# A change to a kernel

A Trainium2 kernel in Tile. Each change is traced through the code before it is run; then its result is given, and at the end why.

## The inputs

From the reference program:

~~~python
D_MODEL = 1024
BATCH = 1
SEQ = 512
DEPTH = 1
HEAD_DIM = 64
D_MIX = D_MODEL
GDN_HEADS = (D_MIX // 2) // HEAD_DIM
GDN_WIDTH = GDN_HEADS * HEAD_DIM
SWA_Q_HEADS = (D_MIX - GDN_WIDTH) // HEAD_DIM
SWA_KV_HEADS = 2
SWA_GROUP = SWA_Q_HEADS // SWA_KV_HEADS
SWA_WIDTH = SWA_Q_HEADS * HEAD_DIM
SWA_KV_WIDTH = SWA_KV_HEADS * HEAD_DIM
WINDOW = 128
CONV_WIDTH = 4
CHUNK = 64
D_FF = ((8 * D_MODEL // 3 + 255) // 256) * 256
PROJ_WIDTH = 4 * GDN_WIDTH + 2 * GDN_HEADS + SWA_WIDTH + 2 * SWA_KV_WIDTH
EPS = 1e-6
N_META = 16
N_BRANCH = 4
POOL_WINDOWS = (2, 4, 8, 16)
POOL_GROUP = 64
POOL_W = POOL_GROUP * 4
MLA_HEADS = 8
QK_NOPE = 64
QK_ROPE = 32
V_DIM = 64
Q_RANK = 256
KV_RANK = 128
ROPE_THETA = 10000.0
MLA_W = MLA_HEADS * V_DIM
Q_BLOCK = 128
CONF_W = 256
CONF_K = 31
SC_W = 256
SC_K = 3
IN_W = sum(IN_SPLITS)
_drawn_inputs = setup_inputs
def setup_inputs(seed=0):
    out = dict(first_inputs(seed))
    for name, value in second_inputs(seed + 1).items():
        if name != "x":
            out[name + "_2"] = value
    return out
def setup_inputs(seed=0):
    import zlib
    import numpy as np
    out = dict(_drawn_inputs(seed))
    spreads = {}
    factors = {'q_norm_w': 3.929,
     'k_norm_w': 4.373,
     'gate_bias_2': 8.0,
     'pool_scale_2': 19.297,
     'q_norm_g_2': 8.0,
     'kv_norm_g_2': 8.0,
     'conf_dw_b_2': 6.435,
     'conf_ln_g_2': 23.499,
     'conf_ln_b_2': 50.204,
     'sinks': 4.001}
    for name, (base, spread) in spreads.items():
        noise = np.random.default_rng([zlib.crc32(name.encode()), seed]).standard_normal(out[name].shape)
        drawn = base * np.exp(spread * noise) if base else spread * noise
        out[name] = __import__('jax').numpy.asarray(drawn.astype(out[name].dtype))
    for name, factor in factors.items():
        out[name] = (out[name] * factor).astype(out[name].dtype)
    return out
~~~

## The kernel

This version passes the check below. Parts that the changes do not touch are left out, as marked.

~~~python
from contextlib import ExitStack
import numpy as np
import concourse.bass as bass
import concourse.tile as tile
from concourse import mybir
F32 = mybir.dt.float32
F32R = mybir.dt.float32r
I32 = mybir.dt.int32
AF = mybir.ActivationFunctionType
ALU = mybir.AluOpType
AX = mybir.AxisListType
PSUM = bass.MemoryType.PSUM
SYNC = mybir.DependencyInfo(mybir.DependencyClass.Sync, mybir.DependencyReason.DATA)
P = 128
T = 512
# ... lines 16 to 27 stand in the diff
HEADS_AT = (1, 2, 3, 5, 8, 11, 13, 15)
EPS = 1e-6
NF = 22
NM = 16
TM = T + NM
Z2 = ("ckv", "cq", "ga", "a", "pv", "sc", "sx", "bg", "pg", "cg", "sg", "mg", "gl")
Z2N = (1, 2, 2, 2, 2, 2, 2, 2, 2, 2, 2, 4, 32)
NEG = -1e30
VEC = {}
# ... lines 37 to 45 left out
for _n, _w in (("ident", 128), ("negq", 128), ("tri", 128), ("negm", 128), ("lev", 128), ("dist", 256),
               ("slope", 8), ("islope", 8), ("m16", 16), ("m2", 2), ("blk", 128)):
# ... lines 48 to 51 left out
def _constants():
# ... lines 53 to 62 left out
    c[:, CST["blk"]:][:, :P] = s // 16 == t // 16
# ... lines 64 to 71 left out
def _rope():
    inv = (1.0 / (10000.0 ** (np.arange(0, 32, 2, dtype=np.float32) / np.float32(32)))).astype(np.float32)
    ang = np.arange(TM, dtype=np.float32)[None, :] * inv[:, None]
# ... lines 75 to 84 left out
def _pack(inp):
# ... lines 86 to 119 left out
    w2 = f["w_in_2"][0]
    cs = lambda o, n: [r(o + P * i, o + P * i + P) for i in range(n)]
    zt = {"ckv": cs(768, 1), "cq": cs(512, 2), "ga": cs(1696, 2), "a": cs(1440, 2), "pv": cs(0, 2),
          "sc": cs(2464, 2), "sx": cs(2720, 2), "bg": cs(2208, 2), "pg": cs(256, 2), "cg": cs(1952, 2),
          "sg": cs(2976, 2), "mg": cs(928, 4), "gl": cs(3232, 32)}
    kr = np.zeros((D, P), np.float32)
    kr[:, 64:96] = w2[:, 896:928]
    kr[:, 96:112] = w2[:, 912:928]
    kr[:, 112:128] = w2[:, 896:912]
    a["win2"] = np.concatenate([tiles(kr)] + [tiles(w2, np.concatenate(zt[n])) for n in Z2])
# ... lines 130 to 134 left out
    for n in ("pool", "mla", "conf", "sc"):
# ... lines 136 to 181 left out
def build(ctx, tc, A, out):
    nc = tc.nc
    V, S, G, E = nc.vector, nc.scalar, nc.gpsimd, nc.tensor
    scope = [ctx]
    def pool(name, bufs=1, **kw):
        return scope[0].enter_context(tc.tile_pool(name=name, bufs=bufs, **kw))
    const = pool("const")
    res = pool("res")
    wp = pool("wp")
    hm = pool("hm")
    st = pool("st")
    ps = pool("ps", space=PSUM)
# ... lines 194 to 196 left out
    def psum(stream="mm"):
        i = turns[stream] = turns.get(stream, -1) + 1
        t = banks[stream][i % len(banks[stream])]
        return ps.tile([P, 512], F32, tag=f"b{t}", name=f"ps_{stream}")
# ... lines 201 to 203 left out
    def xtile(k):
        return res.tile([P, T], F32, name=f"x{k}", tag=f"x{k}")
    xT = [xtile(k) for k in range(KD)]
    S.dma_start(out=vec, in_=A["vec"])
# ... lines 208 to 228 left out
        S.activation(out=hi[:, 0:n, :], in_=raw[:, 0:n, :], func=AF.Copy)
# ... lines 230 to 232 left out
        S.activation(out=hi, in_=src, func=AF.Copy, scale=1.0 if scale is None else scale)
# ... lines 234 to 238 left out
        S.activation(out=t, in_=t, func=AF.Copy, scale=s)
    def mm3(dst, w, wk, x, first=True, last=True):
# ... lines 241 to 247 left out
    S.activation(out=ct, in_=c0, func=AF.Tanh, scale=0.5)
    V.scalar_tensor_tensor(out=cact, in0=ct, scalar=1.0, in1=c0, op0=ALU.add, op1=ALU.mult)
    V.tensor_scalar(out=cact, in0=cact, scalar1=0.5, scalar2=None, op0=ALU.mult)
# ... lines 251 to 254 left out
        V.tensor_copy(out=cpad[:, :, 32 * e:32 * e + 1], in_=cact[:, e:KD:2].rearrange("p (k o) -> p k o", o=1))
    def together(first, last):
        tc.add_manual_dep(first.ins, last.ins.name, SYNC, reason="products side by side")
    def gemv(how, acc, views, loads=()):
# ... lines 259 to 267 left out
        pt = psum("sm")[:, 0:n]
        for k, src in enumerate(views):
            j = 32 * (k % 4)
            ins = E.matmul(pt[j:j + 32, :], cpad[:, k // 2, k % 2:k % 2 + 32], src, start=k < 4, stop=k >= 4, tile_position=(0, j))
            if k % 4 == 0:
                together(ins, loads[k // 4])
        S.activation(out=acc, in_=pt, func=AF.Copy)
    def columns(acc, c0, step, n):
        pt = psum("sm")
# ... lines 277 to 279 left out
        V.tensor_tensor(out=mod[:, sl_], in0=pt[:, 0:n],
                        in1=vec[:, VEC["b_ada"] + sl_.start:VEC["b_ada"] + sl_.stop:step], op=ALU.add)
# ... lines 282 to 285 left out
                t = gp.tile([P, 4, T], F32, tag=tag, name="ada")
                early.extend(t[:, i, :] for i in range(4))
            else:
                early.extend(gp.tile([P, T], F32, tag=tag, name="ada", bufs=n) for _ in range(n))
# ... lines 290 to 295 left out
    def adaln1(k, raws):
        views = [raws[kk // 2][0][:, kk % 2 * 2 * P:kk % 2 * 2 * P + 2 * P] for kk in range(KD)]
        acc = accp.tile([P, T], F32, tag="acc", name="acc", bufs=2)[:, 0:2 * P]
        gemv("E", acc, views, [raws[3][1]] * 2)
        columns(acc, k, 8, 2)
    def adaln2(g, how, ring):
        views, loads = [], []
        for i in range(4):
            src = A["ada2"][g, i].rearrange("p a b -> p (a b)")
            raws = ring()
            w = 2 * T // len(raws)
            for n, raw in enumerate(raws):
                ins = nc.sync.dma_start(out=raw, in_=src[:, n * w:(n + 1) * w])
                views += [raw[:, j:j + T] for j in range(0, w, T)]
            if i % 2:
                loads.append(ins)
        acc = accp.tile([P, T], F32, tag="acc", name="acc", bufs=2)
        gemv(how, acc, views, loads)
        columns(acc, 16 + 4 * g, 1, 4)
    accp = pool("accp", 2)
    def rsqrt(t, w, sfx=""):
        p_ = t.shape[0]
        yt = st.tile([P, 32], F32, tag="rsy" + sfx, name="rsy", bufs=2)
        zt = st.tile([P, 32], F32, tag="rsz" + sfx, name="rsz", bufs=2)
        y, z = yt[0:p_, 0:w], zt[0:p_, 0:w]
        V.tensor_scalar(out=y.bitcast(I32), in0=t.bitcast(I32), scalar1=1, scalar2=None, op0=ALU.logical_shift_right)
        V.tensor_scalar(out=y.bitcast(I32), in0=y.bitcast(I32), scalar1=-1.0, scalar2=float(0x5F3759DF),
                        op0=ALU.mult, op1=ALU.add)
        for it in range(3):
            V.tensor_tensor(out=z, in0=t, in1=y, op=ALU.mult)
            V.scalar_tensor_tensor(out=z, in0=z, scalar=-0.5, in1=y, op0=ALU.mult, op1=ALU.mult)
            V.scalar_tensor_tensor(out=t if it == 2 else y, in0=z, scalar=1.5, in1=y, op0=ALU.add, op1=ALU.mult)
    def work(w=T):
        return st.tile([P, TM], F32, tag="work", name="work", bufs=4)[:, 0:w]
    def rms_stat(tiles, n, width=T, scratch=work):
        acc = st.tile([P, T], F32, tag="sqacc", name="sqacc")
        S.activation(out=acc[:, 0:width], in_=tiles[0], func=AF.Square)
        for x in tiles[1:]:
            sq = scratch()
            S.activation(out=sq[:, 0:width], in_=x, func=AF.Square)
            V.tensor_tensor(out=acc[:, 0:width], in0=acc[:, 0:width], in1=sq[:, 0:width], op=ALU.add)
        nb = -(-width // P)
        pt = psum("sm")
        for b in range(nb):
            w = min(P, width - b * P)
            ins = E.matmul(pt[0:w, b:b + 1], acc[:, b * P:b * P + w], ones[:, 0:1], start=True, stop=True)
        w = min(P, width)
        rs = st.tile([P, NB], F32, tag="rs", name="rs", bufs=2)
        V.tensor_scalar(out=rs[0:w, 0:nb], in0=pt[0:w, 0:nb], scalar1=1.0 / n, scalar2=EPS, op0=ALU.mult, op1=ALU.add)
        rsqrt(rs[0:w, 0:nb], nb)
        return rs, ins
    def rms_spread(rs, width=T):
        bc = psum("g")
        for b in range(-(-width // P)):
            w = min(P, width - b * P)
            ins = E.matmul(bc[:, b * P:b * P + w], rs[0:w, b:b + 1].to_broadcast([w, P]), ident[0:w, 0:w],
                           start=True, stop=True)
        return bc, ins
    def rms_bc(tiles, n, width=T):
        return rms_spread(rms_stat(tiles, n, width)[0], width)[0]
    def modulated(xt, bc, w, sh, sc, hh, hl):
        a = st.tile([P, 1], F32, tag="a", name="a", bufs=2)
        V.scalar_tensor_tensor(out=a, in0=mod[:, sc:sc + 1], scalar=1.0, in1=w, op0=ALU.add, op1=ALU.mult)
        t1 = work()
        V.tensor_tensor(out=t1, in0=xt, in1=bc, op=ALU.mult)
        S.activation(out=t1, in_=t1, func=AF.Identity, scale=a, bias=mod[:, sh:sh + 1])
        split(t1, hh, hl)
    gp = pool("gp")
    gs = pool("gs")
    sw = pool("sw")
    early_slots()
    raws, fw = [], []
    def first_w(i):
        if i == 0:
            raw = wp.tile([P, 8, P], F32, tag="raw", name="raw", bufs=3)[:, :, 0:64]
            nc.sync.dma_start(out=raw, in_=A["gab"])
            w = sw.tile([P, 8, 64], F32R, tag="sc", name="wgab", bufs=2)
            S.activation(out=w, in_=raw, func=AF.Copy)
            V.tensor_tensor(out=w[:, :, 32:48], in0=raw[:, :, 0:16], in1=w[:, :, 0:16].bitcast(F32), op=ALU.subtract)
            return w
        if i < 2:
            return load_w(A["win"][FIRST[i] - 1], eng=(V, G)[i % 2])
        raw = load_w(A["win"][FIRST[i] - 1], split=False)
        parts = []
        if i == 2:
            t = gp.tile([P, 4, T], F32R, tag="gz", name="wfirst")
            tl = [t[:, j, :] for j in range(4)]
        else:
            tl = [sw.tile([P, T], F32R, tag=t, name="wfirst", bufs=2 if t == "pT" else 1) for t in ("ksT", "Vs", "pT", "pT")]
        for n in range(2):
            a_, b_ = tl[2 * n:2 * n + 2]
            split(raw[:, 4 * n:4 * n + 4, :].rearrange("p a b -> p (a b)"), a_, b_, eng=(V, G)[i % 2])
            parts.append((a_, b_))
        return Halves(parts[0][0], parts[1][0]), Halves(parts[0][1], parts[1][1])
    for k in range(KD):
        raws.append(ada1_load(k))
        if k == 0:
            nc.sync.dma_start(out=cst, in_=A["cst"][:, 0:NCB])
        if k % 2:
            fw.append(first_w(k // 2))
    nc.sync.dma_start(out=csta, in_=A["cst"][:, NCB:NCST])
    nc.sync.dma_start(out=rows, in_=A["rows"].to_broadcast([P, 24]))
    nc.sync.dma_start(out=metat, in_=A["metaT"])
    bc1 = rms_bc(xT, D)
    fp = [psum() for _ in FIRST]
    h = []
    for k in range(KD):
# ... lines 403 to 406 left out
        h.append((hh, hl))
        for n in range(2):
            E.matmul(fp[0][0:64, :], fw[0][:, k, :], h[k][n], start=k + n == 0, stop=k + n == KD)
        for w, pt in zip(fw[1:], fp[1:]):
            mm3(pt, w, [k], [h[k]], first=k == 0, last=k == KD - 1)
    started = dict(zip(FIRST, fp))
    def spare_w(i):
        raw = load_w(A["win"][i - 1], split=False)
        parts = []
        for n in range(2):
            a_, b_ = [gp.tile([P, T], F32R, tag="qkT", name="wfirst", bufs=8) for _ in range(2)]
            split(raw[:, 4 * n:4 * n + 4, :].rearrange("p a b -> p (a b)"), a_, b_)
            parts.append((a_, b_))
        return Halves(parts[0][0], parts[1][0]), Halves(parts[0][1], parts[1][1])
    spare = {i: spare_w(i) for i in SPARE}
    def proj(i):
        if i in started:
            return started.pop(i)
        w = spare.pop(i) if i in spare else load_w(A["win"][i - 1])
        pt = psum()
        mm3(pt, w, range(KD), h)
        return pt
    def g2k(tag, bufs=1, dt=F32):
        return gp.tile([P, T], dt, tag=tag, name=tag, bufs=bufs)
    def tr4(src, dst):
        for b in range(NB):
            E.transpose(dst[:, b * P:(b + 1) * P], src[:, b * P:(b + 1) * P], ident)
    pt = proj(0)
    gab = xtile(6)
    S.activation(out=gab[0:64, :], in_=pt[0:64, :], func=AF.Copy)
    pt = psum("sm")
# ... lines 438 to 440 left out
    sp = gs.tile([P, 8, 32], F32, name="sp")
    gsum = gs.tile([P, NB, 16], F32, name="gsum")
    S.activation(out=gsum, in_=ptv[:, :, 0:16], func=AF.Copy)
    V.tensor_tensor(out=gsum, in0=ptv[:, :, 32:48], in1=gsum, op=ALU.add)
    b8 = lambda ap: ap.rearrange("p (b h) -> p b h", b=NB)
    r8 = lambda ap: ap.rearrange("p (o h) -> p o h", o=1).to_broadcast([P, NB, 8])
    xa, mn, ea, z, z2, po, ga, beta = [sp[:, i, :] for i in range(8)]
    V.tensor_tensor(out=b8(xa), in0=gsum[:, :, 0:8], in1=r8(rows[:, 0:8]), op=ALU.add)
    S.activation(out=b8(beta), in_=gsum[:, :, 8:16], func=AF.Tanh, scale=0.5)
    V.tensor_scalar(out=beta, in0=beta, scalar1=0.5, scalar2=0.5, op0=ALU.mult, op1=ALU.add)
    V.tensor_scalar(out=mn, in0=xa, scalar1=-1.0, scalar2=None, op0=ALU.mult)
    V.tensor_tensor(out=mn, in0=mn, in1=xa, op=ALU.min)
    S.activation(out=ea, in_=mn, func=AF.Exp)
    V.tensor_scalar(out=z, in0=ea, scalar1=2.0, scalar2=None, op0=ALU.add)
    V.reciprocal(out=z, in_=z)
    V.tensor_tensor(out=z, in0=z, in1=ea, op=ALU.mult)
    V.tensor_tensor(out=z2, in0=z, in1=z, op=ALU.mult)
    V.tensor_scalar(out=po, in0=z2, scalar1=1.0 / 17, scalar2=None, op0=ALU.mult)
    for d in (15, 13, 11, 9, 7, 5, 3):
        V.scalar_tensor_tensor(out=po, in0=po, scalar=1.0 / d, in1=z2, op0=ALU.add, op1=ALU.mult)
    V.scalar_tensor_tensor(out=po, in0=po, scalar=1.0, in1=z, op0=ALU.add, op1=ALU.mult)
    V.tensor_scalar(out=xa, in0=xa, scalar1=0.0, scalar2=None, op0=ALU.max)
    V.scalar_tensor_tensor(out=po, in0=po, scalar=2.0, in1=xa, op0=ALU.mult, op1=ALU.add)
    al = gs.tile([P, 8], F32, name="al")
    S.activation(out=al, in_=rows[:, 8:16], func=AF.Exp)
    V.scalar_tensor_tensor(out=b8(ga), in0=b8(po), scalar=-1.0, in1=r8(al), op0=ALU.mult, op1=ALU.mult)
    pt = psum("sm")
    E.matmul(pt[:, 0:32], cc("tri", P), ga, start=True, stop=True)
    gcol = gs.tile([P, 32], F32, name="gcol")
    V.tensor_copy(out=gcol, in_=pt[:, 0:32])
    egc = gs.tile([P, 32], F32, name="egc")
    S.activation(out=egc, in_=gcol, func=AF.Exp)
    pt = psum("sm")
    E.matmul(pt[:, 0:32], ones.to_broadcast([P, P]), ga, start=True, stop=True)
    kdx = gs.tile([P, 32], F32, name="kdx")
    V.tensor_tensor(out=kdx, in0=pt[:, 0:32], in1=gcol, op=ALU.subtract)
    S.activation(out=kdx, in_=kdx, func=AF.Exp)
    dec = gs.tile([P, 4, 4], F32, name="dec")
    for e in range(2):
        S.activation(out=dec[64 * e:64 * e + 64, :, :].rearrange("p q b -> p b q"),
                     in_=pt[64 * e:64 * e + 64, 0:32].rearrange("p (b q e) -> p b q e", b=NB, e=2)[:, :, :, e], func=AF.Exp)
    pt = psum("sm")
    E.transpose(pt[0:32, 0:P], gcol, ident)
    grow = gs.tile([32, P], F32, name="grow")
    S.activation(out=grow, in_=pt[0:32, 0:P], func=AF.Copy)
    gdram = tc.dram_tile([32, P], F32, name="gdram")
    S.dma_start(out=gdram, in_=grow)
    Zf, Zi, qkT = {}, {}, {}
    for b in range(NB):
        for e in range(2):
            Zf[b, e] = gp.tile([P, T], F32, tag="Z", name="Z", bufs=8)
            nc.sync.dma_start(out=Zf[b, e].rearrange("p (q t) -> p q t", q=4),
                              in_=gdram.rearrange("(o b q e) t -> o b q e t", o=1, b=NB, e=2)[:, b, :, e, :].to_broadcast([P, 4, P]))
    hconv = const.tile([P, 48], F32, name="hconv")
# ... lines 495 to 500 stand in the diff
        wj = lambda j: hconv[:, ct_ * 4 + j:ct_ * 4 + j + 1]
        S.activation(out=y, in_=pt, func=AF.Copy, scale=wj(3))
        for j in (1, 2, 3):
            V.scalar_tensor_tensor(out=y[:, j:T], in0=pt[:, 0:T - j], scalar=wj(3 - j), in1=y[:, j:T],
                                   op0=ALU.mult, op1=ALU.add)
        th = xtile(6 + turn[0] % 2)
        turn[0] += 1
# ... lines 508 to 517 stand in the diff
        S.activation(out=sq, in_=pt, func=AF.Square)
        V.tensor_reduce(out=dst, in_=sq.rearrange("p (g d) -> p g d", d=64), axis=AX.X, op=ALU.add)
        V.tensor_scalar(out=dst, in0=dst, scalar1=scale, scalar2=EPS, op0=ALU.mult, op1=ALU.add)
        rsqrt(dst, 8)
    qT, kT = {}, {}
    rk = gs.tile([P, 3, NB * 8], F32, name="rk")
    rq = gs.tile([P, 3, NB * 8], F32, name="rq")
    x16 = gs.tile([P, T], F32, name="x16")
    tile_of = lambda kind, p: 1 + 6 * (p // 2) + 2 * kind + p % 2
    def head_sums(src, dst, p):
        pt = psum("g")
        tr4(src, pt)
        sq = work()
        S.activation(out=sq, in_=pt, func=AF.Square)
        V.tensor_reduce(out=dst.rearrange("p (b q e) -> p b q e", b=NB, e=2)[:, :, p, :],
                        in_=sq.rearrange("p (b e d) -> p b e d", e=2, d=64), axis=AX.X, op=ALU.add)
# ... lines 534 to 538 left out
    def key_scales():
        V.tensor_scalar(out=rk[:, 0, :], in0=rk[:, 0, :], scalar1=EPS, scalar2=None, op0=ALU.add)
        V.reciprocal(out=rk[:, 1, :], in_=rk[:, 0, :])
        V.tensor_tensor(out=rk[:, 1, :], in0=rk[:, 1, :], in1=beta, op=ALU.mult)
        V.tensor_copy(out=rk[:, 2, :], in_=rk[:, 0, :])
        rsqrt(rk[:, 2, :], 32)
        V.tensor_tensor(out=rk[:, 2, :], in0=rk[:, 2, :], in1=rk[:, 0, :], op=ALU.mult)
    def key_rows(p):
        pt = psum("g")
        for b in range(NB - 1):
            E.transpose(pt[:, b * P:(b + 1) * P], kT[p][:, b * P:(b + 1) * P], ident)
        w = (NB - 1) * P
        V.tensor_tensor(out=Kt[:, p, 0:w].rearrange("p (b e d) -> p b e d", e=2, d=64),
                        in0=pt[:, 0:w].rearrange("p (b e d) -> p b e d", e=2, d=64),
                        in1=kdx.rearrange("p (b q e o) -> p b q e o", b=NB, e=2, o=1)[:, 0:NB - 1, p, :, :]
                        .to_broadcast([P, NB - 1, 2, 64]), op=ALU.mult)
    def queries(p):
        qT[p] = g2k("qT", 4)
        conv_silu(tile_of(1, p), p, qT[p])
        head_sums(qT[p], rq[:, 0, :], p)
    def values(p):
        vT = conv_silu(tile_of(2, p), 8 + p, None)
        pt = psum("g")
        tr4(vT, pt)
        V.tensor_tensor(out=Vt[:, p, :].rearrange("p (b e d) -> p b e d", e=2, d=64),
                        in0=pt.rearrange("p (b e d) -> p b e d", e=2, d=64),
                        in1=rk[:, 2, :].rearrange("p (b q e o) -> p b q e o", b=NB, e=2, o=1)[:, :, p, :, :]
                        .to_broadcast([P, NB, 2, 64]), op=ALU.mult)
    def a3(t):
        return t.rearrange("p (b t) -> p b t", b=NB)
    def bcm(ap):
        return ap.rearrange("p (o t) -> p o t", o=1).to_broadcast([P, NB, P])
    def htile(tag):
        return hm.tile([P, TM], F32, tag=tag, name=tag)[:, 0:T]
    rot = {"n": 0}
    def tmp_tile(b):
# ... lines 575 to 577 left out
        return htile(f"l{4 + rot['n'] % 4}")
    def decay(b, e):
# ... lines 580 to 587 left out
        fill.extend(lambda q=q: part(q) for q in range(4))
    g16 = lambda t: t.rearrange("p (h r) -> p h r", r=16)
    per_head = lambda t, n=16: t.rearrange("p (h o) -> p h o", o=1).to_broadcast([P, t.shape[1], n])
    per_row = lambda t, n=32: t.rearrange("p (o r) -> p o r", o=1).to_broadcast([P, n, t.shape[1]])
    def key_products(b):
        sl_ = slice(b * P, (b + 1) * P)
        kk = []
        def part(q, e):
            if q + e == 0:
                kk.extend(psum("blk") for _ in range(2))
# ... lines 598 to 605 left out
            if q == 3:
                for g in range(4):
                    w = slice(32 * g, 32 * g + 32)
                    S.activation(out=c32[0][w, b * 8 + e:b * 8 + 8:2, :], in_=a3(at)[w, :, w], func=AF.Copy)
        fill.extend(lambda q=q, e=e: part(q, e) for e in range(2) for q in range(4))
    c32 = []
    def block_inverse():
        lo = gs.tile([P, T], F32R, tag="on", name="a16l")
        hi = gs.tile([P, T], F32R, tag="tt", name="a16h")
        av = c32[0][:, :, 0:16]
        V.tensor_scalar(out=av, in0=av, scalar1=cc("m2", 1), scalar2=None, op0=ALU.mult)
        V.scalar_tensor_tensor(out=av, in0=c32[0][:, :, 16:32], scalar=cc("m2", 1, 1), in1=av, op0=ALU.mult, op1=ALU.add)
        split(av, g16(hi), g16(lo))
        kt_ = gp.tile([P, 4, T], F32R, tag="Kt", name="sel")
        sel = [kt_[:, j, :] for j in range(4)]
        for j in range(4):
            G.tensor_tensor(out=a3(sel[j]), in0=bcm(cc("blk", P)),
                            in1=cc("m16", 16)[:, j:16:4].rearrange("p (j o) -> p j o", o=1).to_broadcast([P, 4, P]), op=ALU.mult)
        x = g16(x16)
        V.tensor_copy(out=x, in_=per_row(cc("m16", 16)))
        for j in range(15):
            n = 15 - j
            ne = n + n % 2
            pt = psum("blk")[:, 0:32 * ne]
            for i, w in enumerate((lo, hi)):
                E.matmul(pt, sel[j % 4][:, j // 4 * P:j // 4 * P + P], g16(w)[:, :, 16 - ne:16], start=i == 0, stop=i == 1)
            tmp = gs.tile([P, T], F32, tag="vn", name="tmp", bufs=2)[:, 0:32 * n].rearrange("p (h r) -> p h r", r=n)
            V.tensor_tensor(out=tmp, in0=pt.rearrange("p (h r) -> p h r", r=ne)[:, :, ne - n:ne],
                            in1=x[:, :, j:j + 1].to_broadcast([P, 32, n]), op=ALU.mult)
            V.tensor_tensor(out=x[:, :, j + 1:16], in0=x[:, :, j + 1:16], in1=tmp, op=ALU.subtract)
    def inverse(b):
# ... lines 637 to 643 stand in the diff
                for r in ends:
                    c = slice(q * P + r.start, q * P + r.stop)
                    E.matmul(dst[r, c], left[r, c], right[r, c], start=True, stop=True)
# ... lines 647 to 658 stand in the diff
        for q in range(4):
            for e in range(2):
                o = 64 * e
                E.matmul(qk[e][:, cs[q]], kT[q][o:o + 64, s], qT[q][o:o + 64, s], start=True, stop=True)
        for e in range(2):
            dt = qkT[b, e]
            V.tensor_tensor(out=dt, in0=qk[e], in1=dt, op=ALU.mult)
        yield
        for e in range(2):
            z = Zi[b, e]
            pp = psum(stream)
            products(pp, at[e], x[e])
            pj = tmp_tile(b)
            for r in ends:
                V.tensor_tensor(out=a3(pj)[r, :, r], in0=a3(pp)[r, :, r],
                                in1=bcm(cc("lev", P))[r, :, r], op=ALU.mult)
            pz = psum(stream)
            products(pz, pj, z)
            for r in ends:
                V.tensor_tensor(out=a3(z)[r, :, r], in0=a3(z)[r, :, r], in1=a3(pz)[r, :, r], op=ALU.subtract)
            V.transpose(out=x[e], in_=z)
        yield
        for e in range(2):
            z = a3(Zi[b, e])
            pp = psum(stream)
            products(pp, at[e], x[e])
            pj = blank[e]
            for o in (0, 64):
                S.activation(out=a3(pj)[o + 32:o + 64, :, o:o + 32], in_=a3(pp)[o + 32:o + 64, :, o:o + 32], func=AF.Copy)
            pz = psum(stream)
            products(pz, pj, Zi[b, e])
            for o in (0, 64):
                S.activation(out=z[o:o + 32, :, o + 32:o + 64], in_=a3(pz)[o:o + 32, :, o + 32:o + 64], func=AF.Copy, scale=-1.0)
    def state_product(dst, xT_, St, b, stream):
        d4 = dst.rearrange("p (q e d) -> p q e d", q=4, e=2)
        g4 = egc[:, b * 8:b * 8 + 8].rearrange("p (q e) -> p q e", q=4)
        for e in range(2):
            o = 64 * e
            pk = psum(stream)
# ... lines 698 to 700 left out
            V.tensor_tensor(out=d4[:, :, e, :], in0=pk[:, 0:256].rearrange("p (q d) -> p q d", q=4),
                            in1=g4[:, :, e:e + 1].to_broadcast([P, 4, 64]), op=ALU.mult)
    states = [None]
    vns = [None] * NB
    hcol = lambda t: t.rearrange("p (h o) -> p h o", o=1).to_broadcast([P, 8, 64])
    h3 = lambda t: t.rearrange("p (h d) -> p h d", h=8)
    blk = lambda t, b, hd: t[b, hd % 2][:, hd // 2 * P:hd // 2 * P + P]
    def recur(b):
        s = slice(b * P, (b + 1) * P)
        St = states[-1]
        tt = gs.tile([P, 4, P], F32, tag="tt", name="tt")
        if b:
            state_product(tt.rearrange("p q w -> p (q w)"), kT, St, b, "rec")
            V.tensor_tensor(out=tt, in0=Vt[:, :, s], in1=tt, op=ALU.subtract)
            src = tt
        else:
            src = Vt[:, :, s]
# ... lines 718 to 721 left out
        for hd in range(8):
            E.matmul(px[lo, hs(hd)], half(Zi, hd, lo, lo), src[lo, hd // 2, hs(hd % 2)], start=True, stop=True)
        x1 = work()[lo, :]
        S.activation(out=x1, in_=px[lo, :], func=AF.Copy)
        pa = psum("inv")
        for hd in range(8):
            E.matmul(pa[hi, hs(hd)], half(Zf, hd, lo, hi), x1[:, hs(hd)], start=True, stop=True)
        V.tensor_tensor(out=tt[hi], in0=src[hi], in1=pa[hi, :].rearrange("p (q w) -> p q w", q=4), op=ALU.subtract)
        for hd in range(8):
            E.matmul(px[hi, hs(hd)], half(Zi, hd, hi, hi), tt[hi, hd // 2, hs(hd % 2)], start=True, stop=True)
        vn = vns[b] = gs.tile([P, T], F32, tag="vn", name="vn", bufs=2)
        V.tensor_tensor(out=h3(vn), in0=h3(px), in1=hcol(rk[:, 1, b * 8:b * 8 + 8]), op=ALU.mult)
        if b < NB - 1:
            pS = psum("rec")
            for hd in range(8):
                o = 64 * (hd % 2)
                q = hd // 2
                E.matmul(pS[o:o + 64, q * 64:(q + 1) * 64], Kt[:, q, b * P + o:b * P + o + 64], vn[:, hd * 64:(hd + 1) * 64],
                         start=True, stop=True)
            Sn = gs.tile([P, 4, 64], F32, tag="St", name="St", bufs=3)
            psv = pS[:, 0:256].rearrange("p (q d) -> p q d", q=4)
            if b:
                V.tensor_tensor(out=Sn, in0=St, in1=dec[:, :, b:b + 1].to_broadcast([P, 4, 64]), op=ALU.mult)
# ... lines 745 to 747 left out
            states.append(Sn)
    def outputs(b):
        s = slice(b * P, (b + 1) * P)
        St, vn = states[b], vns[b]
        on = gs.tile([P, T], F32, tag="on", name="on")
# ... lines 753 to 755 left out
        for hd in range(8):
            E.matmul(po_[:, hd * 64:(hd + 1) * 64], blk(qkT, b, hd), vn[:, hd * 64:(hd + 1) * 64], start=True, stop=True)
        if b:
            V.tensor_tensor(out=on, in0=on, in1=po_, op=ALU.add)
        else:
            S.activation(out=on, in_=po_, func=AF.Copy)
        sq = work()
        S.activation(out=sq, in_=on, func=AF.Square)
        f0 = gs.tile([P, 8], F32, tag="fs", name="fs", bufs=2)
        V.tensor_reduce(out=f0, in_=h3(sq), axis=AX.X, op=ALU.add)
        V.tensor_tensor(out=f0, in0=f0, in1=rq[:, 1, b * 8:b * 8 + 8], op=ALU.mult)
        V.tensor_scalar(out=f0, in0=f0, scalar1=EPS, scalar2=None, op0=ALU.add)
        rsqrt(f0, 8, "s")
        V.tensor_tensor(out=f0, in0=f0, in1=rq[:, 2, b * 8:b * 8 + 8], op=ALU.mult)
        V.tensor_tensor(out=h3(on), in0=h3(on), in1=hcol(f0), op=ALU.mult)
        pt = psum("so")
        for q in range(4):
            E.transpose(pt[:, q * P:(q + 1) * P], on[:, q * P:(q + 1) * P], ident)
        V.tensor_tensor(out=gz[:, :, s], in0=pt.rearrange("p (q t) -> p q t", q=4), in1=gz[:, :, s], op=ALU.mult)
    def gate_z(p):
        pt = proj(13 + p)
        th = xtile(4 + p % 2)
        S.activation(out=th, in_=pt, func=AF.Tanh, scale=0.5)
        S.activation(out=gz[:, p, :], in_=pt, func=AF.Copy, scale=hgw)
# ... lines 780 to 825 stand in the diff
        k0 = (b - 1) * P if b else 0
        for jj in range(2):
            pp = [psum("swa") for _ in range(2)]
            for j in (2 * jj, 2 * jj + 1):
                f = (j % 2) * 256
                for kv in range(2):
                    o = 64 * kv
                    E.matmul(pp[kv][:, f + c0_:f + 256], qsT[j][o:o + 64, b * P:(b + 1) * P], ksT[o:o + 64, k0:(b + 1) * P],
                             start=True, stop=True)
            for kv in range(2):
                for j in (2 * jj, 2 * jj + 1):
                    f = (j % 2) * 256
                    V.scalar_tensor_tensor(out=sc[kv][:, j, c0_:256], in0=pp[kv][:, f + c0_:f + 256],
                                           scalar=rqs[:, j, b, kv:kv + 1], in1=cc("dist", 256 - c0_, c0_),
                                           op0=ALU.mult, op1=ALU.add)
        for kv in range(2):
            sm = gs.tile([P, 4, 4], F32, tag="smx", name="smx", bufs=2)
            mx, es, dn, nm = [sm[:, i, :] for i in range(4)]
            V.tensor_reduce(out=mx, in_=sc[kv][:, :, c0_:256], axis=AX.X, op=ALU.max)
            V.tensor_tensor(out=mx, in0=mx, in1=cc("slope", 4, 4 * kv), op=ALU.mult)
            V.tensor_tensor(out=mx, in0=mx, in1=rows[:, 16 + 4 * kv:20 + 4 * kv], op=ALU.max)
            V.tensor_scalar(out=nm, in0=mx, scalar1=-1.0, scalar2=None, op0=ALU.mult)
            V.tensor_tensor(out=es, in0=rows[:, 16 + 4 * kv:20 + 4 * kv], in1=mx, op=ALU.subtract)
            S.activation(out=es, in_=es, func=AF.Exp)
            for j in range(4):
                S.activation(out=sc[kv][:, j, c0_:256], in_=sc[kv][:, j, c0_:256], func=AF.Exp, scale=2.0 ** -(4 * kv + j + 1),
                             bias=nm[:, j:j + 1], accum_out=dn[:, j:j + 1])
            V.tensor_tensor(out=dn, in0=dn, in1=es, op=ALU.add)
            V.reciprocal(out=dn, in_=dn)
            for j in range(4):
                scale_by(sc[kv][:, j, c0_:256], dn[:, j:j + 1])
        return sc
    def swa_values(b, sc):
        po_ = psum("po")
        kbs = (0, 1) if b else (1,)
        for kb in kbs:
            pT = []
            for kv in range(2):
                pp = psum("swa")
                for j in range(4):
                    E.transpose(pp[:, j * P:(j + 1) * P], sc[kv][:, j, kb * P:(kb + 1) * P], ident)
                pT.append(sw.tile([P, T], F32, tag="pT", name="pT", bufs=2))
                S.activation(out=pT[kv], in_=pp, func=AF.Copy)
            for kv in range(2):
                o = 64 * kv
                c = (b - 1 + kb) * P + o
# ... lines 872 to 883 stand in the diff
                    decay(b, e)
    key_scales()
# ... lines 886 to 927 stand in the diff
    def mixed_split(c):
        for k in (4, 5, 6, 7, 0, 1, 2, 3):
            split((qsT[k - 4] if k >= 4 else gz[:, k, :])[:, c], mixed[k][0][:, c], mixed[k][1][:, c])
    def old_slots(tag):
        if tag in ("Kt", "Vt", "gz"):
            t = gp.tile([P, 4, T], F32R, tag=tag, name="kept")
            return [t[:, i, :] for i in range(4)]
        if tag == "sc":
            ts = [sw.tile([P, 4, 256], F32R, tag=tag, name="kept", bufs=2).rearrange("p a b -> p (a b)") for _ in range(2)]
            return [t[:, i * T:(i + 1) * T] for t in ts for i in range(2)]
        return [gp.tile([P, T], F32R, tag=tag, name="kept", bufs=4 if tag in ("kT", "qT") else 8) for _ in range(4)]
# ... lines 939 to 957 left out
    xT = [xtile(k) for k in range(KD)]
# ... lines 959 to 961 left out
    banks.update({"mm": (0, 1, 2, 3, 4, 5), "g": (6,), "sm": (7,), "ff": (3, 4, 5, 0)})
    a2 = st.tile([P, KD], F32, name="a2")
    V.scalar_tensor_tensor(out=a2, in0=mod[:, 32:40], scalar=1.0, in1=vec[:, VEC["norm2"]:VEC["norm2"] + KD],
# ... lines 965 to 967 left out
    def normed(c, bc):
        for k in range(KD):
            t1 = work()[:, 0:256]
            V.tensor_tensor(out=t1, in0=xT[k][:, c], in1=bc[:, 0:256], op=ALU.mult)
            S.activation(out=t1, in_=t1, func=AF.Identity, scale=a2[:, k:k + 1], bias=mod[:, 24 + k:25 + k])
            split(t1, h[k][0][:, c], h[k][1][:, c])
    def half_stat(c):
        return rms_stat([x[:, c] for x in xT], D, 256, lambda: sw.tile([P, T], F32, tag="pT", name="sq", bufs=2))
# ... lines 976 to 978 left out
    for q in range(4):
        hooks[FFN_W_AT[q]] = lambda q=q: ws_.append(kept_w(A[("wgate", "wup")[q % 2]][q // 2], ("qkT", "qT", "gz", "sc")[q]))
    hooks[STAT_AT[0]] = lambda: stat.append(half_stat(HALF[0])[0])
    hooks[STAT_AT[1]] = lambda: stat.append(rms_spread(stat[0], 256)[0])
# ... lines 983 to 990 left out
    rs, ins = half_stat(HALF[1])
    with tc.issue_after(ins.ins):
        first_half(2, HALF[0])
    bc, ins = rms_spread(rs, 256)
    with tc.issue_after(ins.ins):
# ... lines 996 to 1001 left out
    accp = pool("accp", 2)
    ff = pool("ff")
    late = [f"a{t}{j}" for j in range(NF - 8, NF) for t in "hl"]
    for j in range(NF):
        if j < 2:
            pg, pu = pts[2 * j:2 * j + 2]
        else:
            pgu = []
            for n in ("wgate", "wup"):
                w = load_w(A[n][j])
                pgu.append(psum())
# ... lines 1013 to 1015 left out
        S.activation(out=th, in_=pg, func=AF.Tanh, scale=0.5)
        fa = ff.tile([P, T], F32, tag="fa", name="fa", bufs=2)
        V.scalar_tensor_tensor(out=fa, in0=th, scalar=1.0, in1=pg, op0=ALU.add, op1=ALU.mult)
        V.tensor_tensor(out=fa, in0=fa, in1=pu, op=ALU.mult)
# ... lines 1020 to 1022 left out
        act.append((ah, al_))
# ... lines 1024 to 1026 left out
        if j in (8, 12):
            adaln2(6 + (j == 12), "V", lambda: [ff.tile([P, T], F32, tag=late.pop(), name="ada") for _ in range(2)])
    for m in range(KD):
        pt = psum()
        for c in range(3):
            n = min(8, NF - 8 * c)
            w = load_w(A["wdown"][m][:, 8 * c:8 * c + n, :], n=n)
            mm3(pt, w, range(n), act[8 * c:8 * c + n], first=c == 0, last=c == 2)
        V.scalar_tensor_tensor(out=xT[m], in0=pt, scalar=mod[:, 40 + m:41 + m], in1=xT[m], op0=ALU.mult, op1=ALU.add)
# ... lines 1036 to 1038 left out
        S.dma_start(out=xkeep[k], in_=xT[k])
    scope[0] = ExitStack()
    sb = pool("sb")
    banks.update({"mm": (0, 1, 2, 3, 4), "g": (5, 6), "sm": (7,), "sc": (4, 5), "tr": (6,), "o": (7,)})
    RL = slice(NM, TM)
    def s2k(tag, bufs=1, w=T, dt=F32):
        return sb.tile([P, w], dt, tag=tag, name=tag, bufs=bufs)
    rope = sb.tile([P, TM + P], F32, name="rope")
    S.dma_start(out=rope, in_=A["rope"])
    poolw = sb.tile([P, 2, P], F32, name="poolw")
    S.dma_start(out=poolw, in_=A["poolw"])
    u = []
    for k in range(KD):
# ... lines 1052 to 1058 left out
        u.append((uh, ul))
    rstd = sb.tile([P, TM], F32, name="rstd")
    V.tensor_copy(out=rstd[:, 0:NM], in_=rmeta)
    with tc.high_priority(offset=400):
        bc = rms_bc(xT, D)
        V.tensor_copy(out=rstd[:, RL], in_=bc)
# ... lines 1065 to 1070 left out
    def zproj(name, i, full=False):
# ... lines 1072 to 1074 left out
        for c in pieces:
            pt = psum()
            mm3(pt[:, 0:c.stop - c.start], w, range(KD), [(a_[:, c], b_[:, c]) for a_, b_ in u])
            res_.append((pt[:, 0:c.stop - c.start], c))
        return res_
    taps = []
    def pump(ins, n=TAPS):
        if taps:
            with tc.issue_after(ins.ins):
                for f in taps[0:n]:
                    f()
            del taps[0:n]
    def znorm(name, i, dst, full=False):
        for pt, c in zproj(name, i, full):
            d = dst[:, c] if full else dst
            ins = V.tensor_tensor(out=d, in0=pt, in1=rstd[:, c], op=ALU.mult)
            pump(ins)
# ... lines 1092 to 1098 left out
        S.activation(out=th, in_=z, func=AF.Tanh, scale=0.5)
        dst = z if dst is None else dst
        V.scalar_tensor_tensor(out=dst, in0=th, scalar=1.0, in1=z, op0=ALU.add, op1=ALU.mult)
# ... lines 1102 to 1182 left out
    rq = small_rsqrt(pt[:, 0:NB], NB, 1.0 / 256)
    rqs = sb.tile([P, 2 * NB], F32, name="rqs")
# ... lines 1185 to 1221 left out
    def pooling(i):
        z = zt()
        znorm("pv", i, z, True)
        s1 = zt()
        G.tensor_tensor(out=s1[:, 1:TM], in0=z[:, 1:TM], in1=z[:, 0:TM - 1], op=ALU.add)
        s2 = zt()
# ... lines 1228 to 1263 left out
    def conformer_norm():
# ... lines 1265 to 1271 left out
        for i in range(2):
# ... lines 1273 to 1275 left out
            else:
                q2 = zt()
# ... lines 1278 to 1295 left out
    def mla_head(hd):
# ... lines 1297 to 1347 left out
        for b in range(NB + 1):
            nk = NM if b == 0 else P
            i0 = max(b - 1, 0)
# ... lines 1351 to 1498 left out
~~~

## The check

Each version is built for the chip and then run in the instruction-level simulator with its race detector on. The run must end, and the outputs must be finite and agree with the reference within bounds. A version can fail by a data race, a semaphore race, a deadlock, NaN or inf, wrong values, a read of memory that it has not written, or a refusal by the build. The simulator fills memory that was never written with NaN and refuses most reads of bytes that still belong to an earlier tile. Tile gives a tile its slot at its first write; tiles of one tag take their slots in the order in which the code first writes them, while other ready work may be reordered; a deadlock over slots is found when the kernel is built.

## Change 1, to the kernel above

~~~diff
--- before.py
+++ after.py
@@ -16,12 +16,13 @@
 D = 1024
 KD = 8
 NB = 4
-FIRST = (0, 17, 18, 19)
-SPARE = (20, 21)
+FIRST = (0, 1, 2, 7)
+SPARE = (8, 17)
 FILL = 8
 TAPS = 2
-EARLY = ("i0", "i0", "i0")
-LATE = ("r0", "i1", "a0", "i1", "i1", "a1", "r1", "i2", "o0", "a2", "i2", "i2", "a3", "r2", "o1", "i3", "a4", "i3", "i3", "a5", "r3", "o2", "o3")
+DENSE = ("K", "V", "q0", "Q0", "q1", "Q1", "B", "q2", "Q2", "q3", "Q3", "s0", "z0", "z1", "s1", "w0", "z2", "i0", "s2", "w1", "z3", "i0",
+         "v0", "s3", "w2", "v1", "i0", "v2", "v3", "w3")
+CHAIN = ("r0", "i1", "a0", "i1", "i1", "a1", "r1", "i2", "o0", "a2", "i2", "i2", "a3", "r2", "o1", "i3", "a4", "i3", "i3", "a5", "r3", "o2", "o3")
 OUT_AT = ("qkT", "Kt", "Z", "kT", "Vt", "Z")
 FFN_W_AT = (0, 1, 5, 7)
 STAT_AT = (2, 4)
@@ -495,6 +496,11 @@
     V.tensor_scalar(out=hconv, in0=vec[:, VEC["conv"]:VEC["conv"] + 48], scalar1=0.5, scalar2=None, op0=ALU.mult)
     turn = [0]
     fill = []
+    def side(ins):
+        for f in fill[0:FILL]:
+            with tc.issue_after(ins.ins):
+                f()
+        del fill[0:FILL]
     def conv_silu(i, ct_, dst):
         pt = proj(i)
         y = xtile(4 + turn[0] % 2)
@@ -508,10 +514,7 @@
         S.activation(out=th, in_=y, func=AF.Tanh)
         dst = y if dst is None else dst
         ins = V.scalar_tensor_tensor(out=dst, in0=th, scalar=1.0, in1=y, op0=ALU.add, op1=ALU.mult)
-        for f in fill[0:FILL]:
-            with tc.issue_after(ins.ins):
-                f()
-        del fill[0:FILL]
+        side(ins)
         return dst
     def kstat(pt, dst, scale):
         sq = work()
@@ -637,7 +640,7 @@
         at, x = {}, {}
         s = slice(b * P, (b + 1) * P)
         cs = [slice(q * P, (q + 1) * P) for q in range(4)]
-        stream = "blk" if b == 0 else "inv"
+        stream = "g" if b == 0 else "inv"
         ends = (slice(0, 64), slice(64, P))
         def products(dst, left, right):
             for q in range(4):
@@ -647,12 +650,12 @@
         for e in range(2):
             i = 2 * (b % 2) + e
             at[e] = Zf[b, e]
-            z = Zi[b, e] = (sw.tile([P, T], F32, tag=("ksT", "Vs")[e], name="z") if b == 0 else htile(f"h{i}") if b == 1 else
+            z = Zi[b, e] = ((st.tile([P, T], F32, tag="sqacc", name="z"), accp.tile([P, T], F32, tag="acc", name="z", bufs=2))[e] if b == 0 else htile(f"h{i}") if b == 1 else
                             htile(f"h{e}") if b == 2 else gp.tile([P, T], F32, tag="Z", name="Z", bufs=8))
             xb = x16.rearrange("p (b q e o r) -> p b q e o r", b=NB, e=2, o=1, r=16)[:, b, :, e, :, :].to_broadcast([P, 4, 8, 16])
             G.tensor_tensor(out=z.rearrange("p (q k r) -> p q k r", q=4, r=16), in0=xb,
                             in1=cc("blk", P).rearrange("p (a k r) -> p a k r", a=1, r=16).to_broadcast([P, 4, 8, 16]), op=ALU.mult)
-            x[e] = (sw.tile([P, T], F32, tag="pT", name="x", bufs=2) if b == 0 else
+            x[e] = (gs.tile([P, T], F32, tag="vn", name="x", bufs=2) if b == 0 else
                     htile(f"h{4 + i}" if b < 2 else f"l{i}"))
             V.transpose(out=x[e], in_=z)
         qk = [psum(stream) for _ in range(2)]
@@ -780,46 +783,46 @@
         V.scalar_tensor_tensor(out=gz[:, p, :], in0=th, scalar=1.0, in1=gz[:, p, :], op0=ALU.add, op1=ALU.mult)
     hgw = const.tile([P, 1], F32, name="hgw")
     V.tensor_scalar(out=hgw, in0=vc("gdnw"), scalar1=0.5, scalar2=None, op0=ALU.mult)
-    ring2 = lambda: [sw.tile([P, 4, 256], F32, tag="sc", name="ada", bufs=2).rearrange("p a b -> p (a b)")]
     banks.update({"mm": (0, 1, 2), "blk": (3, 7), "sm": (6,), "swa": (3, 7), "po": (6,)})
     qkw = const.tile([P, 1], F32, name="qkw")
     V.tensor_tensor(out=qkw, in0=vc("qw"), in1=vc("kw"), op=ALU.mult)
-    pt = proj(17)
-    kraw = xtile(4)
-    S.activation(out=kraw, in_=pt, func=AF.Copy)
-    pt = psum("g")
-    tr4(kraw, pt)
+    ksT = sw.tile([P, T], F32, name="ksT")
+    Vs = sw.tile([P, T], F32, name="Vs")
+    rqs = sw.tile([P, 4, NB, 2], F32, name="rqs")
     rks = gs.tile([P, 8], F32, name="rks")
-    kstat(pt, rks, 1.0 / 64)
-    V.tensor_tensor(out=kraw.rearrange("p (g d) -> p g d", d=64), in0=pt.rearrange("p (g d) -> p g d", d=64),
-                    in1=rks.rearrange("p (g o) -> p g o", o=1).to_broadcast([P, 8, 64]), op=ALU.mult)
-    pt = psum("g")
-    tr4(kraw, pt)
-    ksT = sw.tile([P, T], F32, name="ksT")
-    V.tensor_scalar(out=ksT, in0=pt, scalar1=qkw, scalar2=None, op0=ALU.mult)
-    pt = proj(18)
-    vraw = xtile(5)
-    S.activation(out=vraw, in_=pt, func=AF.Copy)
-    pt = psum("g")
-    tr4(vraw, pt)
-    Vs = sw.tile([P, T], F32, name="Vs")
-    S.activation(out=Vs, in_=pt, func=AF.Copy)
-    qsT = []
-    rqs = sw.tile([P, 4, NB, 2], F32, name="rqs")
-    for j in range(4):
+    qsT = {}
+    def swa_keys():
+        pt = proj(17)
+        kraw = xtile(4)
+        S.activation(out=kraw, in_=pt, func=AF.Copy)
+        pt = psum("g")
+        tr4(kraw, pt)
+        kstat(pt, rks, 1.0 / 64)
+        V.tensor_tensor(out=kraw.rearrange("p (g d) -> p g d", d=64), in0=pt.rearrange("p (g d) -> p g d", d=64),
+                        in1=rks.rearrange("p (g o) -> p g o", o=1).to_broadcast([P, 8, 64]), op=ALU.mult)
+        pt = psum("g")
+        tr4(kraw, pt)
+        side(V.tensor_scalar(out=ksT, in0=pt, scalar1=qkw, scalar2=None, op0=ALU.mult))
+    def swa_vals():
+        pt = proj(18)
+        vraw = xtile(5)
+        S.activation(out=vraw, in_=pt, func=AF.Copy)
+        pt = psum("g")
+        tr4(vraw, pt)
+        S.activation(out=Vs, in_=pt, func=AF.Copy)
+    def swa_queries(j):
         pt = proj(19 + j)
-        t = xtile(j)
+        t = qsT[j] = xtile(j)
         S.activation(out=t, in_=pt, func=AF.Copy)
-        qsT.append(t)
         pt = psum("g")
         tr4(t, pt)
         kstat(pt, rqs[:, j, :, :].rearrange("p b e -> p (b e)"), 1.0 / 64)
         isl = cc("islope", 5, j)[:, 0:5:4].rearrange("p (o e) -> p o e", o=1).to_broadcast([P, NB, 2])
-        V.tensor_tensor(out=rqs[:, j, :, :], in0=rqs[:, j, :, :], in1=isl, op=ALU.mult)
+        side(V.tensor_tensor(out=rqs[:, j, :, :], in0=rqs[:, j, :, :], in1=isl, op=ALU.mult))
     def swa_scores(b):
         c0_ = 0 if b else P
-        if b % 2:
-            t = gp.tile([P, 4, T], F32, tag="gz", name="sc").rearrange("p a t -> p (a t)")
+        if b == 1:
+            t = gp.tile([P, 4, T], F32, tag="Vt", name="sc").rearrange("p a t -> p (a t)")
             sc = [t[:, 2 * T * i:2 * T * i + 2 * T].rearrange("p (a t) -> p a t", a=4) for i in range(2)]
         else:
             sc = [sw.tile([P, 4, 256], F32, tag="sc", name="sc", bufs=2) for _ in range(2)]
@@ -872,12 +875,9 @@
                 E.matmul(po_[o:o + 64, :], Vs[:, c:c + 64], pT[kv], start=kb == kbs[0], stop=kb == 1)
         for j in range(4):
             S.activation(out=qsT[j][:, b * P:(b + 1) * P], in_=po_[:, j * P:(j + 1) * P], func=AF.Copy)
-    swa_sc = [swa_scores(0)]
+    gz = gp.tile([P, 4, T], F32, tag="gz", name="gz")
     for p in range(4):
         keys(p)
-        if p < 3:
-            swa_sc.append(swa_scores(p + 1))
-        swa_values(p, swa_sc[p])
         if p == 0:
             for b in range(NB):
                 for e in range(2):
@@ -886,42 +886,43 @@
     c32.append(gp.tile([P, 4, T], F32, tag="Vt", name="c32").rearrange("p a t -> p (a t)")[:, 0:2 * T].rearrange("p (a b) -> p a b", b=32))
     for b in range(NB):
         key_products(b)
-    for p in range(4):
-        queries(p)
-    for g in fill:
-        g()
-    del fill[:]
-    V.tensor_scalar(out=rq[:, 0, :], in0=rq[:, 0, :], scalar1=EPS, scalar2=None, op0=ALU.add)
-    rsqrt(rq[:, 0, :], 32)
-    V.scalar_tensor_tensor(out=rq[:, 1, :], in0=rq[:, 0, :], scalar=1.0 / 4096, in1=rq[:, 0, :], op0=ALU.mult, op1=ALU.mult)
-    V.tensor_scalar(out=rq[:, 2, :], in0=rq[:, 0, :], scalar1=0.125, scalar2=None, op0=ALU.mult)
-    block_inverse()
-    Kt = gp.tile([P, 4, T], F32, tag="Kt", name="Kt")
-    Vt = gp.tile([P, 4, T], F32, tag="Vt", name="Vt")
+    def query_scales():
+        V.tensor_scalar(out=rq[:, 0, :], in0=rq[:, 0, :], scalar1=EPS, scalar2=None, op0=ALU.add)
+        rsqrt(rq[:, 0, :], 32)
+        V.scalar_tensor_tensor(out=rq[:, 1, :], in0=rq[:, 0, :], scalar=1.0 / 4096, in1=rq[:, 0, :], op0=ALU.mult, op1=ALU.mult)
+        V.tensor_scalar(out=rq[:, 2, :], in0=rq[:, 0, :], scalar1=0.125, scalar2=None, op0=ALU.mult)
     blank = [accp.tile([P, T], F32, tag="acct", name="blank", bufs=2) for _ in range(2)]
     for t in blank:
         G.memset(t, 0.0)
     steps = [inverse(b) for b in range(NB)]
-    def chain(step):
-        kind, b = step[0], int(step[1])
-        if kind == "a":
-            adaln2(b, "E", ring2)
-            return
-        with tc.high_priority(offset=1000):
-            if kind == "i":
-                next(steps[b], None)
-            else:
-                (recur if kind == "r" else outputs)(b)
-    values(0)
-    gz = gp.tile([P, 4, T], F32, tag="gz", name="gz")
-    for p in range(4):
-        if p:
-            values(p)
-            chain(EARLY[p - 1])
-        key_rows(p)
-        gate_z(p)
-    for step in LATE:
-        chain(step)
+    swa_sc = {}
+    ring_n = [0]
+    def ring_x():
+        ring_n[0] += 1
+        return [xtile(4), xtile(5)] if ring_n[0] % 2 else [htile("h4"), htile("h5")]
+    kinds = {"K": lambda i: swa_keys(), "V": lambda i: swa_vals(), "Q": swa_queries, "q": queries, "z": gate_z, "v": values,
+             "s": lambda i: swa_sc.update({i: swa_scores(i)}), "w": lambda i: swa_values(i, swa_sc.pop(i)),
+             "a": lambda i: adaln2(i, "E", ring_x)}
+    first = {"i": lambda b: next(steps[b], None), "r": recur, "o": outputs}
+    for step in DENSE + CHAIN:
+        kind, i = step[0], int(step[1:] or 0)
+        if kind == "B":
+            for g in fill:
+                g()
+            del fill[:]
+            with tc.high_priority(offset=300):
+                block_inverse()
+            Kt = gp.tile([P, 4, T], F32, tag="Kt", name="Kt")
+        elif kind in first:
+            with tc.high_priority(offset=1000):
+                first[kind](i)
+        else:
+            if step == "v0":
+                query_scales()
+                Vt = gp.tile([P, 4, T], F32, tag="Vt", name="Vt")
+            kinds[kind](i)
+            if kind == "v":
+                key_rows(i)
     mixed = [(hm.tile([P, TM], F32R, tag=f"h{p}", name="mh")[:, 0:T], hm.tile([P, TM], F32R, tag=f"l{p}", name="ml")[:, 0:T])
              for p in range(8)]
     HALF = (slice(0, 256), slice(256, T))
~~~

### Trace

**1. The diff, hunk by hunk.**
- Constants: `FIRST` becomes (0, 1, 2, 7) and `SPARE` becomes (8, 17). `EARLY`/`LATE` become `DENSE`/`CHAIN`.
- `side(ins)`: the fill loop of `conv_silu` becomes a helper.
- `inverse`: stream for b = 0 goes from "blk" to "g". `z` for b = 0 moves to tags `sqacc` (st) and `acc` (accp, 2), and `x` for b = 0 moves to `vn` (gs, 2).
- SWA preparation becomes `swa_keys`, `swa_vals` and `swa_queries`, and `qsT` becomes a dict. `swa_scores` uses the `Vt` tag when `b == 1`, else `sc`. Before, odd b used `gz`.
- The `keys` loop no longer contains SWA work, and `gz` is declared earlier.
- The driver: one loop over `DENSE + CHAIN`. `ring_x` replaces `ring2` and uses x4/x5 and h4/h5.

**2. Projections.** `tile_of(0, p)` gives 1, 2, 7, 8 for the keys. Tiles 1, 2, 7 are in `started` and 8 is in `spare`, so `keys` finds them through `proj`. Tile 17 is popped from `spare` in step "K". Tiles 18 to 22 go through `load_w`. Every index is consumed once.

**3. Do the `qkT` slots block?** `spare_w` fills eight `qkT` slots, four for tile 8 and four for tile 17. The later `qkT[b, e]` tiles need them back. Tile 8's four are freed by `proj(8)` in `keys(3)`, and tile 17's four by `proj(17)` in "K". `proj(17)` needs an `mm` bank, which `conv_silu` frees through x4/x5 and x6/x7. None of the printed lines on that path needs a decay result. The body of `decay` is left out, so nothing beyond that is claimed. No cycle shows here.

**4. Fill count.** Decay adds 8 × 4 = 32 parts after `keys(0)`. `keys(1)` to `keys(3)` consume 24. `key_products` adds 4 × 8 = 32, leaving 40. The sides of K, q0, Q0, q1 and Q1 consume 8 each, so the list is empty before "B". `c32` is complete when `block_inverse` reads it.

**5. New homes for inverse(0).** `vn` (2 slots) is used by `tmp` in `block_inverse` and then by `x[0]`, `x[1]`. Their last readers are the `products` of the third "i0". `recur(0)` writes its `vn` after that, in "r0". `acc` keeps one slot for `a0` beside `Zi[0, 1]`, and `Zi` is last read in "r0", before "a0". `sqacc` is next written by the later `half_stat`. These close by order in `CHAIN`.

**6. `ring_x`.** Each call returns two 512-wide tiles, so `w = 2 * T // len(raws)` = 512, and four calls give eight views. Calls 1 and 2 take x4, x5, h4, h5. Calls 3 and 4 reuse them once matmuls k = 0 to 3 have read them. `together(ins, loads[0])` makes k = 0 wait only for the load of i = 1, which does not depend on those matmuls. `inverse(1)` to `inverse(3)` take h2, h3, h6, h7, h0, h1 and l0 to l3, so h4/h5 are not shared with these. No cycle.

**7. The `Vt` tag.** Code order of first writes from `c32` to v0 is `c32` (fills), `sc` of s1, then the real `Vt` at v0. `c32` is last read in "B", before s1. s1's tile is last read in w1, which stands before v0 in `DENSE`. It closes.

**8. The `sc` tag: who holds its two slots at each trip?** The lines are:
`if b == 1:` → `Vt`; else `sc = [sw.tile([P, 4, 256], F32, tag="sc", name="sc", bufs=2) for _ in range(2)]`.
One `swa_scores` call on this path takes both slots, one for each kv.
- s0: `wgab` was read by `fp[0]`'s matmuls and is released. s0 takes both slots.
- s1: `Vt`, so `sc` is untouched.
- w0: transposes read s0's tiles and release both.
- s2: takes both slots, after w0.
- w1: reads the `Vt` tile. s2's tiles stay.
- s3: `b == 1` is false, so two more `sc` tiles are needed.

The order near the end of `DENSE` is `"v0", "s3", "w2", "v1", "i0", "v2", "v3", "w3"`. So s3 precedes w2, the only release of s2's tiles.

**9. Can w2 simply be scheduled ahead of the blocked s3?** Other ready work may be reordered, so the question is whether w2 needs anything s3 holds. Banks: `banks.update({... "swa": (3, 7), "po": (6,)})`.
- s3, jj = 0: `pp = [psum("swa") for _ in range(2)]` takes one tile in b3 and one in b7. The matmuls `E.matmul(pp[kv][:, f + c0_:f + 256], qsT[j]..., ksT...)` write them. Their only readers are `V.scalar_tensor_tensor(out=sc[kv][:, j, c0_:256], in0=pp[kv]...)`, the first writes of s3's `sc` tiles. These need a slot that s2 holds.
- s3, jj = 1: two more tiles in b3 and b7, written after the jj = 0 pair is released.
- w2: for each kb and kv, `pp = psum("swa")`, then `E.transpose(pp[...], sc[kv][:, j, kb * P:(kb + 1) * P], ident)`. These tiles are again b3 or b7, and in code order they come after all four of s3's `pp` tiles in those tags.

Tiles of one tag are first written in code order. Therefore w2's first transpose waits for a bank that s3's `pp` must release. That release waits for the score operation on the Vector engine, which waits for an `sc` slot. That slot is released only after w2's transposes have read s2's tiles.

**10. Does any line break the cycle?** `ps` is `pool("ps", space=PSUM)` with one buffer per tag, so b3 and b7 hold one tile each. The `sc` tag has exactly two buffers, and the other users (`wgab`, s0) are long released, so no third slot exists. The later "kept" `sc` tiles come afterwards. `gz`, the previous home for b = 3, is now the live gate tile. The `high_priority` blocks of the `DENSE + CHAIN` loop cover only "i", "r", "o" and `block_inverse`, and priority cannot supply a slot. The old arrangement had s1 and s3 on `gz`, with s2 after w0, so no scores call waited on the values call after it.

The cycle uses only printed lines and stands on every schedule: s3 scores → `sc` slot → w2 transposes → bank 3/7 → s3 scores.

**11. Remaining places.** `int(step[1:] or 0)` handles "K", "V" and "B". `inverse` yields twice, and i0, i1, i2, i3 each appear three times. `key_rows(i)` writes `Kt`, which is bound at "B" before v0. `qsT[k - 4]` works with a dict. GpSimd's new outputs for `z` are in SBUF (`st`, `accp`), which respects the Trainium skill's PSUM page, where GpSimd cannot touch PSUM. The "g" bank list and `tmp_tile` are left out and are not relied on.

**12. Weighing.** No operand refusal or stale read shows in the printed lines. The s3/w2 cycle over the `sc` slots and banks 3 and 7 is unconditional. It would be met while the kernel is built, before any value is computed. The forecast is a deadlock.

Verdict before the run: it deadlocks (chance of passing: 4 in 100).

### Result

The version deadlocked.

~~~text
DeadlockException: Deadlock detected!
Tile x0_3332 (needed by I-3344, InstDMACopy from kernel.py::961) is waiting for a slot of tag 'x0' (without tag= or offset=, a tile's tag is its name) of pool 'res' (bufs=1); all of that tag's slots are held by x0_1016.
Tile x1_3333 (needed by I-3345, InstDMACopy from kernel.py::961) is waiting for a slot of tag 'x1' (without tag= or offset=, a tile's tag is its name) of pool 'res' (bufs=1); all of that tag's slots are held by x1_1172.
Tile x2_3334 (needed by I-3346, InstDMACopy from kernel.py::961) is waiting for a slot of tag 'x2' (without tag= or offset=, a tile's tag is its name) of pool 'res' (bufs=1); all of that tag's slots are held by x2_1405.
Tile x3_3335 (needed by I-3347, InstDMACopy from kernel.py::961) is waiting for a slot of tag 'x3' (without tag= or offset=, a tile's tag is its name) of pool 'res' (bufs=1); all of that tag's slots are held by x3_1509.
Tile ps_swa_2048 (needed by I-2050, InstMatmult from kernel.py::836) is waiting for a slot of tag 'b3' of pool 'ps' (bufs=1); all of that tag's slots are held by ps_swa_2038.
Tile ps_swa_2049 (needed by I-2051, InstMatmult from kernel.py::836) is waiting for a slot of tag 'b7' of pool 'ps' (bufs=1); all of that tag's slots are held by ps_swa_2039.
Tile sc_2036 (needed by I-2044, InstTensorScalarPtr from kernel.py::841) is waiting for a slot of tag 'sc' (without tag= or offset=, a tile's tag is its name) of pool 'sw' (bufs=2); all of that tag's slots are held by sc_1793, sc_1794.
Tile h4_2435 (needed by I-2437, InstDMACopy from kernel.py::309) is waiting for a slot of tag 'h4' (without tag= or offset=, a tile's tag is its name) of pool 'hm' (bufs=1); all of that tag's slots are held by h4_2427.
Tile x4_2431 (needed by I-2433, InstDMACopy from kernel.py::309) is waiting for a slot of tag 'x4' (without tag= or offset=, a tile's tag is its name) of pool 'res' (bufs=1); all of that tag's slots are held by x4_2423.
[cut]
~~~

## Trying a fix

Steps 8 to 10 found this fault: sc_2036 is s3's tile, sc_1793 and sc_1794 are s2's, and ps_swa_2038 and ps_swa_2039 hold b3 and b7. A repair must let w2 release the slots before s3 needs them, so "w2" moves ahead of "s3".

~~~diff
--- before.py
+++ after.py
@@ -22,5 +22,5 @@
 TAPS = 2
 DENSE = ("K", "V", "q0", "Q0", "q1", "Q1", "B", "q2", "Q2", "q3", "Q3", "s0", "z0", "z1", "s1", "w0", "z2", "i0", "s2", "w1", "z3", "i0",
-         "v0", "s3", "w2", "v1", "i0", "v2", "v3", "w3")
+         "v0", "w2", "s3", "v1", "i0", "v2", "v3", "w3")
 CHAIN = ("r0", "i1", "a0", "i1", "i1", "a1", "r1", "i2", "o0", "a2", "i2", "i2", "a3", "r2", "o1", "i3", "a4", "i3", "i3", "a5", "r3", "o2", "o3")
 OUT_AT = ("qkT", "Kt", "Z", "kT", "Vt", "Z")
~~~

The transposes of w2 now take b3 and b7 before the scores of s3, read both `sc` tiles and free them; w2 needs nothing from s3. No tile or byte is added. The waits on x4 and h4 probably follow from w2 blocking bank 6, which `gemv` also uses. The message is cut, and the chain after s3 is untested, so a second fault may be hidden there; a pass is still the likelier outcome. Chance of passing: 74 in 100.

The patched version passed the check.

The run confirms that the build finds an order once "w2" stands before "s3", and that the rest of the change passes the check with it; no hunk was tested alone, and the patched version was not run on a chip. The patch cures the fault. In the printed step list no other scores call stands before the values call that frees its slots. The word "must" above was too strong: other slots for the tiles of s3, where memory allows, would also break this cycle. That was not tried.

## Why change 1 failed

The deciding rule is Tile's: tiles of one tag are first written in code order, so a reader that would free a slot cannot pass the blocked writer when the reader must itself first write a tile of another tag whose slots the blocked work holds or is queued for. Before the change, odd b used tag `gz`, and `swa_values(0, ...)` stood between the scores of b = 0 and b = 2, the two calls that used `sc`.

On a chip. The build stops while the instructions are being ordered, so no program exists and nothing reaches a chip.

The trace in hindsight. Steps 8 to 10 decided it, and they hold: the message names the slots and banks that they name.

Step 3 left the body of `decay` open, and step 4 rested partly on left-out lines of `keys`, `decay` and `key_products`. The pass of the patched version shows that the build finds no deadlock in the moves of steps 3, 5, 6 and 7 once s3 follows w2.

To carry over. When a step list reorders producers and consumers that share a fixed number of slots, walk the list holding each slot until its last use, and check whether that use waits, directly or through other tags, on the blocked producer.
